# A change to a kernel

A Trainium2 kernel in Tile for eight cores. Each change is traced through the code before it is run; then its result is given, and at the end why.

## The inputs

From the reference program:

~~~python
D_MODEL = 1024
BATCH = 1
SEQ = 2048
DEPTH = 1
CHUNK = 64
MEM_LEN = 256
FOX_HEADS = 8
FOX_HEAD_DIM = 64
FOX_WIDTH = FOX_HEADS * FOX_HEAD_DIM
POOL_WIDTH = D_MODEL - FOX_WIDTH
POOL_WINDOWS = (2, 4, 8, 16)
POOL_GROUPS = len(POOL_WINDOWS)
POOL_GROUP_DIM = POOL_WIDTH // POOL_GROUPS
IN_COLS = 3 * FOX_WIDTH + POOL_WIDTH + FOX_HEADS
MEM_HEADS = 4
MEM_HEAD_DIM = 128
MEM_WIDTH = MEM_HEADS * MEM_HEAD_DIM
D_FF = ((-(-8 * D_MODEL // 3) + 255) // 256) * 256
Q_BLOCK = 128
EPS = 1e-6
kernel_name = "fox_pool_hybrid_encoder"
_drawn_inputs = setup_float32
def setup_float32(seed: int = 0) -> dict:
    key = jax.random.key(0)
    ks = jax.random.split(key, 24)
    f32 = jnp.float32
    D = D_MODEL
    def nrm(k, shape, fan_in):
        return jax.random.normal(k, shape, f32) * (fan_in ** -0.5)
    def gain(k, shape):
        return 1.0 + 0.05 * jax.random.normal(k, shape, f32)
    return {
        "x": jax.random.normal(ks[0], (BATCH, SEQ, D), f32),
        "mem": jax.random.normal(ks[1], (BATCH, MEM_LEN, D), f32),
        "g_mix": gain(ks[2], (DEPTH, D)),
        "w_in": nrm(ks[3], (DEPTH, D, IN_COLS), D),
        "b_forget": 3.0 + 0.5 * jax.random.normal(ks[4], (DEPTH, FOX_HEADS), f32),
        "g_q_fox": gain(ks[5], (DEPTH, FOX_HEAD_DIM)),
        "g_k_fox": gain(ks[6], (DEPTH, FOX_HEAD_DIM)),
        "w_pool": nrm(ks[7], (DEPTH, POOL_GROUPS, POOL_GROUP_DIM, POOL_GROUP_DIM), POOL_GROUP_DIM),
        "pool_scale": gain(ks[8], (DEPTH, POOL_WIDTH)),
        "w_out": nrm(ks[9], (DEPTH, D, D), D),
        "g_mem_q": gain(ks[10], (DEPTH, D)),
        "g_mem_kv": gain(ks[11], (DEPTH, D)),
        "w_mem_q": nrm(ks[12], (DEPTH, D, MEM_WIDTH), D),
        "w_mem_kv": nrm(ks[13], (DEPTH, D, 2 * MEM_WIDTH), D),
        "g_q_mem": gain(ks[14], (DEPTH, MEM_HEAD_DIM)),
        "g_k_mem": gain(ks[15], (DEPTH, MEM_HEAD_DIM)),
        "w_mem_out": nrm(ks[16], (DEPTH, MEM_WIDTH, D), MEM_WIDTH),
        "g_ffn": gain(ks[17], (DEPTH, D)),
        "w_gate_up": nrm(ks[18], (DEPTH, D, 2 * D_FF), D),
        "w_down": nrm(ks[19], (DEPTH, D_FF, D), D_FF),
    }
def setup_float32(seed=0):
    import zlib
    import numpy as np
    out = dict(_drawn_inputs(seed))
    spreads = {}
    factors = {'g_q_fox': 6.075,
     'g_k_fox': 5.966,
     'g_mem_q': 8.0,
     'g_mem_kv': 8.0,
     'g_q_mem': 8.0,
     'g_k_mem': 8.0,
     'g_ffn': 8.0}
    for name, (base, spread) in spreads.items():
        noise = np.random.default_rng([zlib.crc32(name.encode()), seed]).standard_normal(out[name].shape)
        drawn = base * np.exp(spread * noise) if base else spread * noise
        out[name] = __import__('jax').numpy.asarray(drawn.astype(out[name].dtype))
    for name, factor in factors.items():
        out[name] = (out[name] * factor).astype(out[name].dtype)
    return out
def setup_inputs():
    return {k: jnp.asarray(v).astype(jnp.bfloat16) for k, v in setup_float32(0).items()}
~~~

## The kernel

This version passes the check below. Parts that the changes do not touch are left out, as marked.

~~~python
import numpy as np
import ml_dtypes
import concourse.bass as bass
import concourse.tile as tile
from concourse import mybir
from concourse.kernels.custom_comms.mesh import (
    tile_mesh_allgather_device,
    tile_mesh_alltoall_device,
)
BF = mybir.dt.bfloat16
HF = mybir.dt.float16
F32 = mybir.dt.float32
# ... lines 13 to 15 left out
GROUPS = [list(range(8))]
# ... lines 17 to 48 left out
def kernel(tc, ins, outs):
# ... lines 50 to 60 left out
    with (
        tc.tile_pool(name="big", bufs=1) as big,
        tc.tile_pool(name="cst", bufs=1) as cst,
        tc.tile_pool(name="main", bufs=1) as mp,
        tc.tile_pool(name="sm", bufs=3) as sm,
        tc.tile_pool(name="ps", bufs=2, space=bass.MemoryType.PSUM) as ps,
    ):
# ... lines 68 to 93 left out
        for nm, n in (("g_mem_q", 8), ("g_mem_kv", 8), ("g_ffn", 8), ("g_q_mem", 1), ("g_k_mem", 1)):
            nc.gpsimd.dma_start(out=gr[row : row + n, :], in_=ins[nm][0].rearrange("(k p) -> k p", p=128))
# ... lines 96 to 101 left out
        identh, tri, ones = cf[:, 0, :], cf[:, 1, :], cf[:, 2, :]
# ... lines 103 to 105 left out
        band = cst.tile([128, 3, 128], HF, name="bandt")
        nc.gpsimd.dma_start(out=band[:], in_=band_d[bass.ds(pid, 1)].rearrange("o p a b -> p (o a) b"))
        sel = cst.tile([128, 2], F32, name="selt")
        nc.gpsimd.dma_start(out=sel[:], in_=sel_d[bass.ds(pid, 1)].rearrange("o p a -> p (o a)"))
        gB = [big.tile([128, 1024], BF, offset=R0 + 32768 + 2048 * n, name=f"gB{n}") for n in range(2)]
        for n, nm in enumerate(("g_mem_q", "g_ffn")):
            nc.gpsimd.dma_start(out=gB[n][:], in_=ins[nm][:, :].to_broadcast([128, 1024]))
            nc.vector.tensor_scalar(gB[n][:], gB[n][:], 32.0, None, op0=ALU.mult)
        ident, mask_n, mask_t = cb[:, 0, :], cb[:, 1, :], cb[:, 2, :]
        neg_half = cst.tile([128, 16], F32, name="neg_half")
        nc.vector.memset(neg_half[:], -0.5)
        ones_b = cst.tile([128, 2], BF, name="ones_b")
        nc.vector.memset(ones_b[:], 1.0)
        gt = cst.tile([128, 40], F32, name="gt")
        gp = tbank("gp", BF)
        nc.tensor.transpose(gp[:, 0:8], gr[0:8, :], ident[0:8, 0:8])
        nc.vector.tensor_copy(gt[:, 0:8], gp[:, 0:8])
        for k in range(8):
            nc.vector.tensor_scalar(win[:, k, 0:257], winb[:, k, 0:257], gt[:, k : k + 1], None, op0=ALU.mult)
        gp2 = tbank("gp2", BF)
        nc.tensor.transpose(gp2[:, 0:34], gr[:], ident[0:34, 0:34])
        nc.vector.tensor_copy(gt[:, 8:34], gp2[:, 8:34])
        gfox = cst.tile([128, 64], F32, name="gfox")
        nc.vector.scalar_tensor_tensor(gfox[:], gk2[:, 0, :], 0.125, gk2[:, 1, :], op0=ALU.mult, op1=ALU.mult)
        gmem = cst.tile([128, 1], F32, name="gmem")
        nc.vector.scalar_tensor_tensor(gmem[:], gt[:, 32:33], 128.0 ** -0.5, gt[:, 33:34], op0=ALU.mult, op1=ALU.mult)
        bfg32 = cst.tile([128, 1], F32, name="bfg32")
        nc.vector.tensor_copy(bfg32[:], bfg[:])
        kts, qts, v1s, pzs, qns, kns = [], [], [], [], [], []
        for ch in range(4):
            kts.append(big.tile([128, 512], HF, offset=R0 + 18464 + 1024 * ch, name=f"kt{ch}"))
            qts.append(big.tile([128, 512], HF, offset=R0 + 4096 + 1024 * ch, name=f"qt{ch}"))
            v1s.append(big.tile([128, 4, 66], HF, offset=R0 + 22560 + 544 * ch, name=f"v1{ch}"))
            pzs.append(big.tile([128, 4, 128], HF, offset=R0 + 24736 + 1024 * ch, name=f"pz{ch}"))
            qns.append(big.tile([128, 4, 72], HF, offset=R0 + 28832 + 576 * ch, name=f"qn{ch}"))
            nc.vector.memset(kts[ch][:], 0.0)
            nc.vector.memset(qts[ch][:], 0.0)
            nc.gpsimd.memset(v1s[ch][:, :, 64:66], 1.0)
            nc.gpsimd.memset(pzs[ch][:, :, 0:64], 0.0)
            nc.gpsimd.memset(qns[ch][:, :, 64:66], 64.0)
        for n in range(2):
            kns.append(big.tile([128, 4, 72], HF, offset=(T0 + 15616, R0 + 32160)[n], name=f"kn{n}"))
            nc.gpsimd.memset(kns[n][:, :, 66:68], 64.0)
        q2b = [big.tile([128, 128], HF, offset=R0 + 36864 + 256 * n, name=f"q2{n}") for n in range(3)]
        for n in range(3):
            nc.vector.memset(q2b[n][:], 0.0)
        cats = [big.tile([128, 128], HF, offset=R0 + 37632 + 256 * n, name=f"cat{n}") for n in range(2)]
        for n in range(2):
            nc.gpsimd.memset(cats[n][:, 64:128], 0.0)
        lsum = cst.tile([128, 4], F32, name="lsum")
        nc.vector.memset(lsum[:, 0:1], 0.0)
        tasks = []
        def T(eng, dur, fn=None, deps=(), p=0, acq=None, rel=()):
            flat = []
            for d in deps:
                flat += d if isinstance(d, list) else [d]
            tasks.append((eng, dur, fn, [d for d in flat if d is not None], p, acq, rel))
            return len(tasks) - 1
        def order():
            n = len(tasks)
            left = [len(t[3]) for t in tasks]
            users = [[] for _ in range(n)]
            for k, t in enumerate(tasks):
# ... lines 169 to 175 stand in the diff
                best = None
                for k, r in ready.items():
                    eng, dur, fn, deps, p, acq, rel = tasks[k]
                    st = max(r, free.get(eng, 0.0)) if eng else r
                    if acq:
                        if not slots[acq]:
                            continue
                        st = max(st, slots[acq][0] + 150)
                    key = (st // 120, p, k, st)
                    if best is None or key < best:
                        best = key
                assert best is not None, "no bank for any task"
                _, _, k, st = best
                eng, dur, fn, deps, p, acq, rel = tasks[k]
                del ready[k]
                end = st + dur
                if eng:
                    free[eng] = end
                if acq:
                    slots[acq].pop(0)
                for tag in rel:
                    slots[tag].append(end)
                    slots[tag].sort()
                done.append((st, k))
                for u in users[k]:
                    left[u] -= 1
                    if not left[u]:
                        r = 0.0
                        for d in tasks[u][3]:
                            de, ue = tasks[d][0], tasks[u][0]
                            lat = 0 if not de or not ue or de == ue == "PE" else 130 if de == ue else 180
                            r = max(r, ends[d] + lat if d != k else end + lat)
                        ready[u] = r
                ends[k] = end
            assert len(done) == n
            return [k for _, k in sorted(done)]
        ends = {}
        COL = 0.56
        zs_, sqs, zps, lsps, zt = {}, {}, {}, {}, {}
        arrive = [T(None, t) for t in (300, 2900, 5100, 8300, 10400, 12500, 14600, 16600)]
        p1_all = []
        def p1(i, p, deps):
            ch, j = i // 4, i % 4
            xi = xT[i // 2][:, :, (i % 2) * 128 : (i % 2 + 1) * 128]
            def square(v):
                sqs[i] = big.tile([128, 8, 128], BF, offset=T0, bufs=2, tag="sq", name="sq")
# ... lines 222 to 233 left out
            def out():
                if j == 0:
                    zs_[ch] = big.tile([128, 4, 264], F32, tag="zs", offset=T0 + 4096, bufs=2, name="zs")
                nc.scalar.copy(zs_[ch][:, j, 0:258], zps[i][:, 0:258])
            v = j % 2 and ch < 3
            a = arrive[i // 2]
            sq = T("V" if v else "A", 602 if v else 947, lambda: square(v), [a], p, acq="sq")
            m0 = T("PE", 4 * 257 * COL, lambda: mm(0), [a], p, acq="f")
            m1 = T("PE", 4 * 257 * COL, lambda: mm(4), [m0], p)
            m2 = T("PE", 260, ssx, [m1, sq], p, rel=("sq",))
            zt[i] = T("A", 300, out, [m2, deps], p - 5, rel=("f",))
            p1_all.extend([sq, m0, m1, m2, zt[i]])
        fa_end, kt_ok, lsum_ok, logs = {}, {}, {}, []
        def fin(ch, p):
            kn, qn = kns[ch % 2], qns[ch]
# ... lines 249 to 254 left out
            def a1():
                for nm, sh in (("st", [128, 3, 4]), ("ss", [128, 4, 2]), ("em", [128, 4]), ("rr", [128, 3, 4]), ("fz", [128, 4]), ("fa", [128, 4])):
                    v[nm] = sm.tile(sh, F32, tag=nm + "z", bufs=2, name=nm + "z")
                nc.vector.tensor_scalar(v["st"][:, 2, :], zs_[ch][:, :, 257], 1.0 / 1024, EPS, op0=ALU.mult, op1=ALU.add)
                nc.vector.tensor_scalar(v["em"][:], v["st"][:, 2, :], EPS, None, op0=ALU.mult)
            def ak():
                v["kf"] = big.tile([128, 4, 64], F32, tag="kf", offset=T0 + 14592, name="kf")
                nc.gpsimd.tensor_tensor(v["kf"][:], zs_[ch][:, :, 64:128], gfox[:].unsqueeze(1).to_broadcast([128, 4, 64]), op=ALU.mult)
            def a2():
                nc.vector.reduce_sum(v["ss"][:], v["qk2"][:].rearrange("p j (a d) -> p j a d", a=2), axis=AX.X)
            def a3():
                for a in range(2):
                    nc.vector.scalar_tensor_tensor(v["st"][:, a, :], v["ss"][:, :, a], 1.0 / 64, v["em"][:], op0=ALU.mult, op1=ALU.add)
            def a4():
                nc.scalar.activation(v["st"][:], v["st"][:], ACT.Ln)
            def a5():
                nc.scalar.activation(v["rr"][:], v["st"][:], ACT.Exp, scale=-0.5)
# ... lines 272 to 275 left out
            def a8():
                nc.vector.scalar_tensor_tensor(v["fa"][:], v["fz"][:], -1.0, v["fz"][:], op0=ALU.mult, op1=ALU.min)
            def a9():
                nc.scalar.activation(v["fa"][:], v["fa"][:], ACT.Exp)
            def a10():
                nc.scalar.activation(v["fa"][:], v["fa"][:], ACT.Ln, bias=1.0)
            def b0():
                nc.vector.tensor_mul(qn[:, :, 0:64], zs_[ch][:, :, 0:64], rb(0))
            def b1():
                nc.vector.tensor_mul(kn[:, :, 0:64], v["kf"][:], rb(1))
            def b2():
                (nc.gpsimd if ch < 3 else nc.vector).tensor_tensor(v1s[ch][:, :, 0:64], zs_[ch][:, :, 128:192], rb(2), op=ALU.mult)
            def b3():
                (nc.gpsimd if ch < 3 else nc.vector).tensor_tensor(pzs[ch][:, :, 64:128], zs_[ch][:, :, 192:256], rb(2), op=ALU.mult)
            def c0():
                v["lsg"] = sm.tile([128, 5], F32, tag="lsg", bufs=2, name="lsg")
                v["lsp"] = sm.tile([128, 2, 5], HF, tag="lsp", bufs=2, name="lsp")
                nc.vector.tensor_copy(v["lsg"][:, 4:5], lsum[:, ch : ch + 1])
                nc.vector.scalar_tensor_tensor(v["lsg"][:, 0:4], v["fz"][:], 0.0, v["fa"][:], op0=ALU.min, op1=ALU.subtract)
            def c1():
                nc.vector.tensor_copy(v["lsp"][:, 0, :], v["lsg"][:])
            def c2():
                nc.vector.tensor_sub(v["lsp"][:, 1, :], v["lsg"][:], v["lsp"][:, 0, :])
            def c3():
                nc.vector.reduce_sum(lsum[:, ch + 1 : ch + 2], v["lsg"][:], axis=AX.X)
            def d0():
                lsp = v["lsp"]
                v["cp"] = cp = bank("cp")
                for m in range(2):
                    nc.tensor.matmul(cp[:, 0:4], lhsT=tri, rhs=lsp[:, m, 0:4], start=(m == 0), stop=False)
                for m in range(2):
                    for j in range(3):
                        nc.tensor.matmul(cp[:, j + 1 : 4], lhsT=ones, rhs=lsp[:, m, j : j + 1].to_broadcast([128, 3 - j]), start=False, stop=False)
                    nc.tensor.matmul(cp[:, 0:4], lhsT=ones, rhs=lsp[:, m, 4:5].to_broadcast([128, 4]), start=False, stop=(m == 1))
            def d1():
                nc.vector.tensor_scalar(kn[:, :, 64], v["cp"][:, 0:4], -1.0 / 64, None, op0=ALU.mult)
            def d2():
                nc.vector.scalar_tensor_tensor(kn[:, :, 65], v["cp"][:, 0:4], -1.0 / 64, kn[:, :, 64], op0=ALU.mult, op1=ALU.subtract)
            def e0():
                v["kp"] = tbank("kp")
                for j in range(4):
                    nc.tensor.transpose(v["kp"][0:66, 512 + j * 128 : 640 + j * 128], qn[:, j, 0:66], identh)
            def e1():
                for j in range(4):
                    nc.tensor.transpose(v["kp"][0:68, j * 128 : (j + 1) * 128], kn[:, j, 0:68], identh)
            def e2():
                nc.vector.tensor_copy(qts[ch][0:66, :], v["kp"][0:66, 512:1024])
            def e3():
                nc.vector.tensor_copy(kts[ch][0:68, :], v["kp"][0:68, 0:512])
            prev = fa_end.get(ch - 1)
            z = [zt[ch * 4 + j] for j in range(4)]
            A0 = T("A", 520, a0, z + [prev], p)
            A1 = T("V", 200, a1, z + [prev], p)
            AK = T("G", 1200, ak, z + [prev], p)
            A2 = T("V", 602, a2, [A0, A1], p)
            A3 = T("V", 146, a3, [A1, A2], p)
            A4 = T("A", 103, a4, [A3], p)
            A5 = T("A", 103, a5, [A4], p)
            A6 = T("V", 73, a6, [A5], p)
            A7 = T("V", 73, a7, [A6], p)
            A8 = T("V", 73, a8, [A7], p)
            A9 = T("A", 97, a9, [A8], p)
            A10 = T("A", 97, a10, [A9], p)
            B0 = T("V", 335, b0, [A5], p + 1)
            B1 = T("V", 335, b1, [A5, AK, kt_ok.get(ch - 2)], p + 1)
            pe_, pd = ("G", 1200) if ch < 3 else ("V", 335)
            B2 = T(pe_, pd, b2, [A5], p + 3)
            B3 = T(pe_, pd, b3, [A5], p + 4)
            C0 = T("V", 140, c0, [A7, A10, lsum_ok.get(ch - 1)], p)
            C1 = T("V", 71, c1, [C0], p)
            C2 = T("V", 73, c2, [C1], p)
            lsum_ok[ch] = T("V", 73, c3, [C0], p + 2) if ch < 3 else None
            D0 = T("PE", 320, d0, [C2], p, acq="m")
            D1 = T("V", 73, d1, [D0, kt_ok.get(ch - 2)], p)
            D2 = T("V", 73, d2, [D1], p, rel=("m",))
            E0 = T("PE", 290, e0, [B0, D2], p, acq="m")
            E1 = T("PE", 290, e1, [B1, D2, E0], p)
            E2 = T("V", 331, e2, [E0], p)
            E3 = T("V", 331, e3, [E1, E2], p, rel=("m",))
            fa_end[ch] = [B0, B1, B2, B3, C2] + ([lsum_ok[ch]] if ch < 3 else [])
            kt_ok[ch] = [E2, E3]
            p1_all.extend(fa_end[ch] + [A10, C0, D2])
            logs.append(A10)
        sends, recvs = [], []
        for s in range(2):
            sends.append(big.tile([128, 8, 128], HF, offset=R0 + 14368 + 2048 * s, name=f"send{s}"))
            recvs.append(mp.tile([128, 8, 128], HF, name=f"recv{s}"))
        mxs, pcs, op = {}, {}, bank("op", "o")
        pcfree = [0, 1, 2]
        q2_ok, p2_end, fin1_ok, fin2_ok, pv_ok = {}, {}, {}, {}, {}
        def nch(i):
            return i // 4 + 1
        def width(i, c):
            return min(i + 1 - c * 4, 4)
        def attend(i, p):
            ch, j, v = i // 4, i % 4, {}
            last = nch(i) - 1
            def s1(c):
                n = width(i, c)
                if c == 0:
                    v["mx"] = sm.tile([128, 4], F32, tag="mx", bufs=4, name="mx")
                v["s1", c] = b = bank("s1", "a")
                nc.tensor.matmul(b[:, 0 : n * 128], lhsT=qts[ch][:, j * 128 : j * 128 + 128], rhs=kts[c][:, 0 : n * 128], start=True, stop=c != last)
                if c == last:
                    nc.tensor.matmul(b[:, (n - 1) * 128 : n * 128], lhsT=ident, rhs=mask_n, start=False, stop=True)
            def red(c):
                nc.vector.reduce_max(v["mx"][:, c : c + 1], v["s1", c][:, 0 : width(i, c) * 128], axis=AX.X)
            def r0():
                v["nm"] = v["mx"][:, 0:1]
                if last:
                    v["nm"] = sm.tile([128, 1], F32, tag="nm", bufs=4, name="nm")[:]
                    nc.vector.tensor_reduce(v["nm"], v["mx"][:, 0 : last + 1], axis=AX.X, op=ALU.max)
            def r1():
                nc.vector.tensor_scalar(qns[ch][:, j, 66:67], v["nm"], -1.0 / 64, None, op0=ALU.mult)
            def r2():
                nc.vector.scalar_tensor_tensor(qns[ch][:, j, 67:68], v["nm"], -1.0 / 64, qns[ch][:, j, 66:67], op0=ALU.mult, op1=ALU.subtract)
            def t0():
                v["q2p"] = tbank("q2p")
                nc.tensor.transpose(v["q2p"][0:68, 0:128], qns[ch][:, j, 0:68], identh)
            def t1():
                nc.vector.tensor_copy(q2b[i % 3][0:68, :], v["q2p"][0:68, 0:128])
            def s2(c):
                v["s2", c] = b = bank("s2", "b")
                for u in range(width(i, c)):
                    sl = b[:, u * 128 : (u + 1) * 128]
                    diag = c * 4 + u == i
                    nc.tensor.matmul(sl, lhsT=kts[c][:, u * 128 : (u + 1) * 128], rhs=q2b[i % 3][:], start=True, stop=not diag)
                    if diag:
                        nc.tensor.matmul(sl, lhsT=ident, rhs=mask_t, start=False, stop=True)
            def ex(c):
                u = pcfree.pop(0)
                pcs[i, c] = u, big.tile([128, 512], HF, offset=R0 + (8192, 9216, 31136)[u], tag=f"pc{u}", name="pc")
                w = width(i, c) * 128
                nc.scalar.activation(pcs[i, c][1][:, 0:w], v["s2", c][:, 0:w], ACT.Exp)
            o = (i % 2) * 256
            def pv(c):
                u, pc = pcs.pop((i, c))
                for k in range(width(i, c)):
                    nc.tensor.matmul(op[:, o : o + 65], lhsT=pc[:, k * 128 : (k + 1) * 128], rhs=v1s[c][:, k, 0:65], start=(c + k == 0), stop=(c * 4 + k == i))
                pcfree.append(u)
            def f0():
                v["rl"] = sm.tile([128, 1], F32, tag="rl", name="rl")
                nc.vector.reciprocal(v["rl"][:], op[:, o + 64 : o + 65])
            def f1():
                nc.vector.tensor_scalar(cats[i % 2][:, 0:64], op[:, o : o + 64], v["rl"][:], None, op0=ALU.mult)
            def g0():
                v["cp2"] = cp2 = bank("cp2")[:, 0:128]
                nc.tensor.matmul(cp2, lhsT=pzs[ch][:, j, :], rhs=band[:, 2 if i == 0 else 0, :], start=True, stop=False)
                if i:
                    nc.tensor.matmul(cp2, lhsT=pzs[(i - 1) // 4][:, (i - 1) % 4, :], rhs=band[:, 1, :], start=False, stop=False)
                nc.tensor.matmul(cp2, lhsT=cats[i % 2][:], rhs=identh, start=False, stop=True)
            def g1():
                nc.scalar.copy(sends[i // 8][:, i % 8, :], v["cp2"])
            base = [kt_ok[ch], q2_ok.get(i - 3)]
            reds = []
            for c in range(nch(i)):
                n = width(i, c)
                m = T("PE", n * 128 * COL + (75 if c == last else 0), (lambda c=c: s1(c)), base + reds[-1:], p + 2, acq="a")
                reds.append(T("V", n * 133 + 66, (lambda c=c: red(c)), [m], p + 1, rel=("a",)))
            R0_ = T("V", 72, r0, reds, p)
            R1 = T("V", 70, r1, [R0_], p)
            R2 = T("V", 70, r2, [R1], p)
            X0 = T("PE", 75, t0, [R2], p, acq="m")
            q2_ok[i] = T("V", 131, t1, [X0, p2_end.get(i - 3)], p, rel=("m",))
            prev = pv_ok.get(i - 1)
            for c in range(nch(i)):
                n = width(i, c)
                m = T("PE", n * 75 + (75 if c == last else 0), (lambda c=c: s2(c)), [q2_ok[i]], p + 1, acq="b")
                e = T("A", n * 107 + 55, (lambda c=c: ex(c)), [m], p, acq="pc", rel=("b",))
                first = [fin1_ok.get(i - 2), fa_end[c]] if c == 0 else [fa_end[c]]
                prev = T("PE", n * 42, (lambda c=c: pv(c)), [e, prev] + first, p, rel=("pc",))
                p2_end[i] = m
            pv_ok[i] = prev
            F0 = T("V", 71, f0, [prev], p)
            fin1_ok[i] = T("V", 192, f1, [F0, fin2_ok.get(i - 2)], p)
            G0 = T("PE", 225, g0, [fin1_ok[i], fa_end[ch]], p, acq="m")
            fin2_ok[i] = G0
            return T("A", 158, g1, [G0], p, rel=("m",))
        wc = big.tile([128, 8, 1024], HF, offset=W0, name="wc")
        wpl = big.tile([64, 128], BF, offset=T0 + 22176, name="wpl")
        wps = big.tile([128, 128], HF, offset=T0 + 22432, name="wps")
        wcm = big.tile([128, 1024], HF, offset=MO0, name="wcm")
        wof = big.tile([64, 1024], BF, offset=MO0 + 2048, name="wof")
        wop = big.tile([128, 1024], BF, offset=MO0 + 4096, name="wop")
        psc = cst.tile([128, 1], BF, name="psc")
        psc32 = cst.tile([128, 1], F32, name="psc32")
        nc.gpsimd.memset(wps[:, 0:64], 0.0)
        w_out = ins["w_out"][0]
        nc.sync.dma_start(out=wpl[:], in_=ins["w_pool"][0, 0])
        with nc.allow_non_contiguous_dma("scale column"):
            nc.sync.dma_start(out=psc[:], in_=ins["pool_scale"].rearrange("o p -> p o"))
        nc.sync.dma_start(out=wof[:], in_=w_out[bass.ds(pid * 64, 64), :])
        nc.sync.dma_start(out=wop[:], in_=w_out[bass.ds(nc.s_assert_within(pid >> 1, 0, 3) * 128 + 512, 128), :])
        wkvb = big.tile([128, 8, 128], BF, offset=GU0 + 20480, name="wkvb")
        wkv = big.tile([128, 8, 128], HF, offset=GU0 + 26624, name="wkv")
        nc.sync.dma_start(out=wkvb[:], in_=ins["w_mem_kv"][0].rearrange("(k p) c -> p k c", p=128))
        mts = []
        for m in range(2):
            mts.append(big.tile([128, 1024], BF, offset=GU0 + 16384 + 2048 * m, name=f"mt{m}"))
            nc.sync.dma_start(out=mts[m][:], in_=ins["mem"][0, m * 128 : (m + 1) * 128, :])
        kvs = big.tile([128, 2, 128], HF, offset=R0 + 44288, name="kvs")
        kva = big.tile([128, 8, 256], HF, offset=R0 + 38400, name="kva")
        wq = big.tile([128, 8, 512], BF, offset=MQ0, name="wq")
        def fold(p, ev):
            v = {}
            def a0():
                nc.vector.tensor_copy(psc32[:], psc[:])
            def a0g():
                nc.gpsimd.tensor_copy(wcm[0:64, :], wof[:])
            def a1():
                v["tp"] = tbank("tp", BF)
                nc.tensor.transpose(v["tp"][:, 0:64], wpl[:], ident[0:64, 0:64])
            def a2():
                nc.vector.tensor_scalar(wps[:, 64:128], v["tp"][:, 0:64], psc32[:], None, op0=ALU.mult)
            def a3(hf):
                v[hf] = bank("ep", "f")
                nc.tensor.matmul(v[hf][:], lhsT=wps[:], rhs=wop[:, hf * 512 : (hf + 1) * 512], start=True, stop=True)
            def a4(hf):
# ... lines 494 to 496 left out
                else:
                    nc.scalar.copy(dst, v[hf][64:128, :])
# ... lines 499 to 501 left out
            A0G = T("G", 4600, a0g, [ev], p)
            A1 = T("PE", 75, a1, [ev], p, acq="m")
            A2 = T("V", 160, a2, [A0, A1], p, rel=("m",))
            outs_ = []
            for hf in range(2):
                M = T("PE", 300, (lambda hf=hf: a3(hf)), [A2], p, acq="f")
                outs_.append(T("V" if hf else "A", 598 if hf else 478, (lambda hf=hf: a4(hf)), [M], p, rel=("f",)))
            return T(None, 8000, None, [T("G", 1000, a5, outs_ + [A0G], p)])
        def rstd_ops(ss, t, r, n, pool):
            if pool:
                nc.gpsimd.tensor_tensor(r[:, 0:n], t[:, 0:n], neg_half[:, 0:n], op=ALU.pow)
            else:
                nc.scalar.activation(t[:, 0:n], t[:, 0:n], ACT.Ln)
                nc.scalar.activation(r[:, 0:n], t[:, 0:n], ACT.Exp, scale=-0.5)
        def memory(p, ev):
            v = {}
            def w0():
                nc.gpsimd.tensor_tensor(wkv[:], wkvb[:], gt[:, 16:24].unsqueeze(2).to_broadcast([128, 8, 128]), op=ALU.mult)
            mT = big.tile([128, 2, 1024], BF, offset=GU0 + 22528, name="mT")
            W = T("G", 4600, w0, [ev], p)
            res, hold = [], None
            def one(m):
                def sq():
                    junk = big.tile([128, 8, 128], BF, tag="sq", bufs=2, offset=T0, name="junk")
                    for nm in ("ss", "t", "r", "s2", "t2", "r2"):
                        v[nm, m] = sm.tile([128, 1], F32, tag="mem" + nm, bufs=2, name="mem" + nm)
                    nc.scalar.activation(junk[:].rearrange("p a b -> p (a b)"), mts[m][:], ACT.Square, accum_out=v["ss", m][:])
                def t0():
                    nc.vector.tensor_scalar(v["t", m][:], v["ss", m][:], 1.0 / 1024, EPS, op0=ALU.mult, op1=ALU.add)
# ... lines 531 to 540 left out
                def nat():
                    v["nat", m] = big.tile([128, 128], F32, tag="nat", offset=R0 + 43008, name="nat")
                    nc.vector.tensor_scalar(v["nat", m][:], v["zb", m][:, 0:128], v["r", m][:], None, op0=ALU.mult)
# ... lines 544 to 546 left out
                def t2():
                    nc.vector.tensor_scalar(v["t2", m][:], v["s2", m][:], 1.0 / 128, EPS, op0=ALU.mult, op1=ALU.add)
                def kn_():
                    nc.vector.tensor_scalar(v["mkn", m][:], v["nat", m][:], v["r2", m][:], None, op0=ALU.mult)
                def tk():
                    v["tk", m] = tbank("tpk")
                    nc.tensor.transpose(v["tk", m][:, 0:128], v["mkn", m][:], identh)
                def sel0():
                    v["kk", m] = big.tile([128, 128], F32, tag="mkt", offset=R0 + 43520, name="mkt")
                    nc.vector.tensor_scalar(v["kk", m][:], v["tk", m][:, 0:128], gmem[:], sel[:, 0:1], op0=ALU.mult, op1=ALU.mult)
                def sel1():
                    nc.vector.scalar_tensor_tensor(kvs[:, m, :], v["nat", m][:], sel[:, 1:2], v["kk", m][:], op0=ALU.mult, op1=ALU.add)
                S = T("A", 1040, sq, [ev], p, acq="sq", rel=("sq",))
                A = T("V", 70, t0, [S], p)
                B = T("A", 330, lambda: rstd_ops(None, v["t", m], v["r", m], 1, False), [A], p)
                C = T("PE", 600, tr, [ev], p, acq="m")
                D = T("V", 598, cpy, [C], p, rel=("m",))
                M = T("PE", 600, mm, [D, W], p, acq="f")
                N = T("V", 263, nat, [M, B, hold], p, rel=("f",))
                Q = T("A", 250, sq2, [N], p)
                t_ = T("V", 70, t2, [Q], p)
                U = T("A", 330, lambda: rstd_ops(None, v["t2", m], v["r2", m], 1, False), [t_], p)
                K = T("V", 192, kn_, [U], p)
                X = T("PE", 75, tk, [K], p, acq="m")
                Y = T("V", 330, sel0, [X], p, rel=("m",))
# ... lines 572 to 575 left out
            end = len(tasks)
            def ag():
                tile_mesh_allgather_device(tc, kva[:], kvs[:].rearrange("p a b -> p (a b)"), "R P F -> S P R F", replica_groups=GROUPS, stream="kv")
            return T(None, 4000, None, [T("G", 1000, ag, res, p)]), list(range(W, end))
# ... lines 580 to 610 left out
        def chain(s, p, recv, kv_ok, wmo_ok, before):
# ... lines 612 to 614 left out
            def alloc():
                v["h"] = mp.tile([128, 1024], F32, tag="h", bufs=2, name="h")
                for nm, w in (("ss0", 2), ("ss1", 2), ("t0", 1), ("t1", 1), ("r0", 1), ("r1", 1), ("ssq", 4), ("tq", 4), ("rq", 4), ("sums", 4), ("rs", 4)):
                    v[nm] = sm.tile([128, w], F32, tag="ch" + nm, bufs=2, name="ch" + nm)
# ... lines 619 to 629 left out
            def sq(hf, ss):
                junk = mp.tile([128, 512], HF, tag="m5", bufs=2, name="hsq")
                nc.scalar.activation(junk[:], v["h"][:, half(hf)], ACT.Square, accum_out=v[ss][:, hf : hf + 1])
            def norm(w, src):
                def a0():
                    nc.vector.tensor_scalar(v[f"t{w}"][:], v[f"ss{w}"][:, 0:1], v[f"ss{w}"][:, 1:2], 1024 * EPS, op0=ALU.add, op1=ALU.add)
                def a2(hf):
                    if hf == 0:
                        v["hn2"] = mp.tile([128, 1024], HF, tag="hb", bufs=2, name="hn2")
                    nc.vector.scalar_tensor_tensor(v["hn2"][:, half(hf)], v["h"][:, half(hf)], v[f"r{w}"][:, 0:1], gB[w][:, half(hf)], op0=ALU.mult, op1=ALU.mult)
                def a3(hf):
                    if hf == 0:
                        v["tph"] = tbank("tph", tag=tag)
                    for k in range(hf * 4, hf * 4 + 4):
                        nc.tensor.transpose(v["tph"][:, k * 128 : (k + 1) * 128], v["hn2"][:, k * 128 : (k + 1) * 128], identh)
                def a4(hf):
# ... lines 646 to 650 left out
                    else:
                        nc.scalar.copy(dst, v["tph"][:, half(hf)])
                A0 = T("V", 70, a0, src, p)
                A1 = T("G" if pool else "A", 500 if pool else 330, lambda: rstd_ops(None, v[f"t{w}"], v[f"r{w}"], 1, pool), [A0], p)
                out_ = []
                for hf in range(2):
                    A2 = T("V", 600, (lambda: a2(0)) if hf == 0 else (lambda: a2(1)), [A1] + out_[-1:], p)
                    A3 = T("PE", 280, (lambda: a3(0)) if hf == 0 else (lambda: a3(1)), [A2] + out_[-1:], p, acq=None if hf else tag)
                    if hf == 0:
                        c0 = T("A", 478, lambda: a4(0), [A3], p)
                        out_.append(A2)
                    else:
                        c1 = T("V", 331, lambda: a4(1), [A3, c0], p, rel=(tag,))
# ... lines 664 to 669 left out
            def q0():
                v["sq"] = mp.tile([128, 4, 128], F32, tag="p2", bufs=2, name="sqq")
                nc.scalar.activation(v["sq"][:].rearrange("p a b -> p (a b)"), v["mq"][:], ACT.Square)
            def q1():
                nc.vector.reduce_sum(v["ssq"][:], v["sq"][:], axis=AX.X)
            def q2_():
                nc.vector.tensor_scalar(v["tq"][:], v["ssq"][:], 1.0 / 128, EPS, op0=ALU.mult, op1=ALU.add)
# ... lines 677 to 679 left out
            def q5():
                v["tpq"] = tbank("tpq", tag=tag)
                for hh in range(4):
                    nc.tensor.transpose(v["tpq"][:, hh * 128 : (hh + 1) * 128], v["mqn"][:, hh, :], identh)
# ... lines 684 to 703 left out
            def ptr(h2):
                if h2 == 0:
                    v["tpp"] = tbank("tpp", tag=tag)
                for hh in (2 * h2, 2 * h2 + 1):
                    for m in range(2):
                        nc.tensor.transpose(v["tpp"][:, (hh * 2 + m) * 128 : (hh * 2 + m + 1) * 128], v["pm"][:, hh, m * 128 : (m + 1) * 128], identh)
            def pcp(h2):
# ... lines 711 to 715 left out
                else:
                    nc.scalar.copy(dst, v["tpp"][:, half(h2)])
# ... lines 718 to 722 left out
            def moc():
                v["moT"] = mp.tile([128, 4, 128], HF, tag="m5", bufs=2, name="moT")
                nc.scalar.copy(v["moT"][:].rearrange("p a b -> p (a b)"), v["mo"][:])
# ... lines 726 to 732 left out
            def pes(n, cost, f, deps):
                last = None
                for k in range(n):
                    last = T("PE", cost, (lambda k=k: f(k)), deps if k == 0 else [last], p, acq=tag if k == 0 else None)
# ... lines 737 to 739 left out
            for hf in range(2):
                m = pes(4, 560, (lambda k, hf=hf: wo(hf, 2 * k)), [recv, before, prev])
                prev = m
                a = T("V", 602, (lambda hf=hf: add0(hf)), [m], p, rel=(tag,))
                wos.append(a)
                sqs_.append(T("A", 560, (lambda hf=hf: sq(hf, "ss0")), [a] + sqs_[-1:], p))
            hT = norm(0, sqs_)
            m = pes(4, 560, (lambda k: mq(2 * k)), hT)
            a = T("A", 478, q0, [m], p)
            a = T("V", 602, q1, [a], p)
            a = T("V", 70, q2_, [a], p)
            a = T("G" if pool else "A", 950 if pool else 330, lambda: rstd_ops(None, v["tq"], v["rq"], 4, pool), [a], p)
            a = T("V", 602, q4, [a], p, rel=(tag,))
            a = T("PE", 290, q5, [a], p, acq=tag)
            a = T("V", 331, q6, [a], p, rel=(tag,))
            exs = []
            for h2 in range(2):
                m = T("PE", 300, (lambda h2=h2: sc(h2)), [a, kv_ok], p, acq=tag)
                b = T("V", 602, (lambda h2=h2: mx(h2)), [m], p)
                for u in range(2):
                    exs.append(T("A", 460, (lambda h2=h2, u=u: ex(h2, u)), [b] + exs[-1:], p, rel=(tag,) if u else ()))
            r = T("V", 94, rc, exs, p)
            pmul_, cps = None, []
            for h2 in range(2):
                pmul_ = T("V", 600, (lambda h2=h2: pmul(h2)), [r, pmul_], p)
                t = T("PE", 280, (lambda h2=h2: ptr(h2)), [pmul_] + ([t] if h2 else []), p, acq=None if h2 else tag)
                cps.append(T("V" if h2 else "A", 331 if h2 else 478, (lambda h2=h2: pcp(h2)), [t] + cps, p, rel=(tag,) if h2 else ()))
            m = T("PE", 580, mo, cps, p, acq=tag)
            a = T("A", 478, moc, [m], p, rel=(tag,))
            sqs_, prev = [], None
            for hf in range(2):
                m = pes(2, 560, (lambda k, hf=hf: wo2(hf, 2 * k)), [a, wmo_ok, prev])
                prev = m
                b = T("V", 602, (lambda hf=hf: add1(hf)), [m], p, rel=(tag,))
                sqs_.append(T("A", 560, (lambda hf=hf: sq(hf, "ss1")), [b] + sqs_[-1:], p))
# ... lines 775 to 778 left out
        def unit(s, f0, p, deps):
# ... lines 780 to 790 left out
            def th():
                v["th"] = big.tile([128, 256], F32, tag="th", bufs=3, offset=AA0 + 5632, name="th")
                nc.scalar.activation(v["th"][:], v["b"][:, 0:256], ACT.Tanh, scale=0.5)
            def tg():
                v["tg"] = big.tile([128, 256], HF, tag="tg", bufs=3, offset=AA0 + 8704, name="tg")
                nc.vector.scalar_tensor_tensor(v["tg"][:], v["th"][:], 1.0, v["b"][:, 0:256], op0=ALU.add, op1=ALU.mult)
            def at():
                nc.vector.scalar_tensor_tensor(acts[s][:, f0 : f0 + 2, :].rearrange("p a b -> p (a b)"), v["tg"][:], 0.5, v["b"][:, 256:512], op0=ALU.mult, op1=ALU.mult)
            last = None
            for half in range(2):
                for j in range(2):
                    last = T("PE", 535, (lambda half=half, j=j: mm(half, j)), deps if last is None else [last], p, acq=None if half + j else tag)
            a = T("A", 300, th, [last], p)
            a = T("V", 330, tg, [a], p)
            return T("V", 330, at, [a, last], p, rel=(tag,))
        def down(s, p, deps, wd_ok):
            v = {}
            pieces = ((0, 512), (512, 256), (768, 256)) if s else ((0, 512), (512, 512))
            def mm(n, f):
                c0, w = pieces[n]
                if f == 0:
                    v[n] = bank("fo", "m" if n else "o")
                for g in (f, f + 1):
                    nc.tensor.matmul(v[n][:, 0:w], lhsT=acts[s][:, g, :], rhs=wd[g][:, c0 : c0 + w], start=(g == 0), stop=(g == FT - 1))
            def add(n):
                c0, w = pieces[n]
                if n == 0:
                    v["ot"] = mp.tile([128, 1024], BF, tag="hb", bufs=2, name="ot")
                nc.vector.tensor_add(v["ot"][:, c0 : c0 + w], v[n][:, 0:w], states[s]["h"][:, c0 : c0 + w])
            def send(n):
                c0, w = pieces[n]
                land = big.tile([128, 8, w], BF, offset=(MQ0, GU0)[s] + c0 * 16, name=f"land{s}{n}")
                tile_mesh_allgather_device(tc, land[:], v["ot"][:, c0 : c0 + w], "R P F -> S P R F", replica_groups=GROUPS, stream=f"o{s}{n}")
                nc.sync.dma_start(out=out[s * 1024 : (s + 1) * 1024, c0 : c0 + w].rearrange("(r p) c -> p r c", r=8), in_=land[:])
            end = None
            for n in range(len(pieces)):
                last = None
                tag = "m" if n else "o"
                for f in range(0, FT, 2):
                    last = T("PE", pieces[n][1] * 2 * 0.52 + 10, (lambda n=n, f=f: mm(n, f)), (deps if last is None else [last]) + [wd_ok[min(f // 4, 4)]], p + n, acq=None if f else tag)
                a = T("V", 602, (lambda n=n: add(n)), [last], p, rel=(tag,))
                end = T("G", 800, (lambda n=n: send(n)), [a, end], p)
            return end
        for i in range(8):
            p1(i, 10 * i, None)
            if i % 4 == 3:
                fin(i // 4, -200)
        gu0_ok = T(None, 26000)
        fold_ok = fold(130, T(None, 21000))
        kv_ok, mem_all = memory(140, T(None, 22000))
        load_res(0)
        load_wq()
        load_gu(0, 4)
        snd = []
        for i in range(8, 12):
            p1(i, 105 + 10 * (i - 8), None)
        fin(2, -200)
        for i in range(8):
            snd.append(attend(i, 100 + 10 * i))
        def a2a(s):
            tile_mesh_alltoall_device(tc, recvs[s][:], sends[s][:], replica_groups=GROUPS, stream=f"a{s}")
        recvA = T(None, 2500, None, [T("G", 1000, lambda: a2a(0), snd, 0)])
        for i in range(12, 16):
            p1(i, 175 + 10 * (i - 12), None)
        fin(3, -200)
        exp_set = T("A", 1300, lambda: nc.scalar.preload_act_table_set("exp_and_others"), logs + mem_all, -100)
        wmos = []
        def late1():
            wmos.append(big.tile([128, 4, 1024], BF, offset=MO0, name="wmo"))
            load_wmo(recvs[0][0:1, 0, 0:1])
            load_res(1)
        l1 = T(None, 0, late1, [recvA, fold_ok, kv_ok], 0)
        g1 = T(None, 0, lambda: load_gu(4, 8, recvs[0][0:1, 0, 0:1]), [l1] + mem_all, 0)
        g2 = T(None, 0, lambda: load_gu(8, 22, recvs[0][0:1, 0, 0:1]), [g1, fold_ok] + p1_all + mem_all, 0)
        gu_ok = [gu0_ok, T(None, 11000, None, [g1])] + [T(None, 7000 + 6300 * k, None, [g2]) for k in range(1, 5)]
        wmo_ok = T(None, 5500, None, [l1])
        hA, _ = chain(0, 150, [recvA, fold_ok, exp_set], kv_ok, wmo_ok, None)
        snd = []
        for i in range(8, 16):
            snd.append(attend(i, 200 + 20 * (i - 8)))
        recvB = T(None, 2500, None, [T("G", 1000, lambda: a2a(1), snd + [recvA, hA], 0)])
        hB, wos = chain(1, 500, [recvB], kv_ok, wmo_ok, hA)
        lw = T(None, 0, lambda: load_wd(recvs[1][0:1, 0, 0:1]), [recvB, hA] + wos + snd, 0)
        wd_ok = [T(None, 2500 + 3300 * (k + 1), None, [lw]) for k in range(5)]
        ua = [unit(0, f0, 1000 + f0, [hA, gu_ok[f0 // 4]]) for f0 in range(0, FT, 2)]
        da = down(0, 1050, [ua, lw, hB], wd_ok)
        ub = [unit(1, f0, 1100 + f0, [hB, gu_ok[f0 // 4], ua[-1]]) for f0 in range(0, FT, 2)]
# ... lines 878 to 883 stand in the diff
~~~

## The check

Each version is built for the chip and then run in the instruction-level simulator with its race detector on. The run must end, and the outputs must be finite and agree with the reference within bounds. A version can fail by a data race, a semaphore race, a deadlock, NaN or inf, wrong values, a read of memory that it has not written, or a refusal by the build. The simulator fills memory that was never written with NaN and refuses most reads of bytes that still belong to an earlier tile. Tile gives a tile its slot at its first write; tiles of one tag take their slots in the order in which the code first writes them, while other ready work may be reordered; a deadlock over slots is found when the kernel is built.

## Change 1, to the kernel above

~~~diff
--- before.py
+++ after.py
@@ -169,7 +169,7 @@
                 for d in t[3]:
                     users[d].append(k)
             free = {}
-            slots = {"a": [0.0] * 2, "b": [0.0] * 2, "m": [0.0], "f": [0.0] * 2, "o": [0.0], "pc": [0.0] * 3, "sq": [0.0] * 2}
+            slots = {"a": [0.0] * 2, "b": [0.0] * 2, "m": [0.0, 0.0], "f": [0.0] * 2, "o": [0.0], "pc": [0.0] * 3, "sq": [0.0] * 2}
             ready = {k: 0.0 for k in range(n) if not left[k]}
             done = []
             while ready:
@@ -878,6 +878,15 @@
         down(1, 1300, [ub, da], wd_ok)
         E = mybir.EngineType
         with tc.manual_schedule(engines={E.PE, E.Activation, E.DVE}):
-            for k in order():
+            od = order()
+            import collections
+            bu = collections.Counter()
+            for k in od:
+                t = tasks[k]
+                if t[0]: bu[int((ends[k]) // 10000), t[0]] += t[1] / 10000
+            print("MODEL end %.1f" % (max(ends.values()) / 1000), "recvA %.1f hA %.1f recvB %.1f hB %.1f kv %.1f fold %.1f P1 %.1f snd %.1f ua %.1f ub %.1f" % tuple(max(ends[q] for q in (z if isinstance(z, list) else [z])) / 1000 for z in (recvA, hA, recvB, hB, kv_ok, fold_ok, p1_all, snd, ua, ub)))
+            for w in range(20):
+                print("MODEL", w * 10, " ".join("%s %.2f" % (e, bu[w, e]) for e in ("PE", "V", "A", "G")))
+            for k in od:
                 if tasks[k][2]:
                     tasks[k][2]()
~~~

### Trace

1. The diff, hunk by hunk.
   - In `order()`, the planner's `slots["m"]` goes from `[0.0]` to `[0.0, 0.0]`. It touches pool tag "m" only as the plan counts it, and so the order in which the PE, Activation and DVE work is written.
   - At the end, `order()` is stored in `od`, a Counter is filled from `tasks` and `ends`, two kinds of MODEL lines are printed, and the issue loop walks `od`. No buffer is touched.

2. The printing. Can it raise an error? `ends` gets an entry for every task because `ends[k] = end` runs for each task popped and `assert len(done) == n` follows. The first format has ten `%.1f` fields after "end", and the tuple has ten members: recvA, hA, recvB, hB, kv_ok, fold_ok, p1_all, snd, ua, ub. Lists pass through `max`, and integers are wrapped in `[z]`. `p1_all` holds task indices only, because `fa_end` adds `lsum_ok[ch]` only for `ch < 3`. The loop over `od` calls each function once, as before. This hunk closes.

3. What the plan promises. `order()` admits a task with `acq` only if `slots[acq]` is not empty, and gives the slot back at the end of the task carrying `rel`. The order is then replayed under `manual_schedule(engines={E.PE, E.Activation, E.DVE})`, so those three queues keep the written sequence. Before the change, the next "m" acquirer started at least 150 after the last "m" reader had ended. Every reader of tile n therefore stood before the first write of tile n+1.

4. How many real "m" banks are there? The body of `bank`/`tbank` is left out, and the diff does not touch it. The Trainium skill's PSUM page gives 8 banks of 2 KiB per partition. `tbank` is used to column 1024 of a 2-byte type (`v["kp"][0:66, 512 + j * 128 : ...]` up to 1024), which is 2 KiB. A "bank" is used to column 512 of fp32, also 2 KiB. The old table gives a 2 + b 2 + m 1 + f 2 + o 1 = 8, the full memory. A second "m" bank would make 9, and no other tag was reduced in the table. So "m" has one real slot on this arithmetic, and the new plan counts a bank that is not there.

5. Is a surplus planned slot only a stall? Take two "m" tiles in a row whose readers remain in order. In `down(1, ...)`, pieces n=1 and n=2 both use "m", at priorities 1301 and 1302. The n=1 chain of eleven PE tasks has latency 0 between PE tasks and the lower p, so n=2 waits unless a weight delay opens a gap. `add(1)` then precedes `add(2)` on V. In the unbroken case n=2's first matmul waits for `add(1)`, which has all it needs. That pattern only stalls.

6. Can an older tile's reader be written after a reader of the newer tile on the same queue? Take `memory` and `attend`, which overlap in the plan. `C = T("PE", 600, tr, [ev], p, acq="m")` has p = 140, and `D = T("V", 598, cpy, [C], p, rel=("m",))` reads it. The body of `tr` is left out, but its acquire and release are printed. `X0 = T("PE", 75, t0, [R2], p, acq="m")` of an attend with i < 8 has p = 100 + 10i, and its reader is `q2_ok[i]` on V, 131 long.
   - Let C end at time e. D is ready at e + 180.
   - With the second planned slot, X0 starts at e and ends at e + 75. Its copy `t1` is ready at e + 255.
   - V is often in a `red` of `n * 133 + 66`, 598 for n = 4. If that ends at e + 300, both D and `t1` have st = e + 300, and the key `(st // 120, p, k, st)` picks `t1` for i < 4, since 100 to 130 is below 140.
   - DVE then holds `t1`, then D.

7. That order on the real machine with one slot. X0's transpose is the first write of `q2p` and waits until the tile of C is released. The release waits for D. D stands behind `t1` on the DVE queue. `t1` waits for X0. This is a closed cycle: X0 → D → `t1` → X0. Under the old table X0 could not be placed before D had ended, so the cycle could not form.

8. The same with `fin`, whose p is -200. X0 of some attend ends at e, and `t1` is ready at e + 180. `D0 = T("PE", 320, d0, [C2], p, acq="m")` takes the second planned slot and ends at e + 320. `D1` is ready at e + 500. If a 598-long `red` holds V until about e + 600, D1 at -200 beats `t1` at 100 or more. D1 waits for the `cp` matmuls, these wait for `q2p`'s release, and that sits behind D1 in `t1`. Here too the cycle closes. `fin(1)`, `fin(2)` and `fin(3)` all run beside attends.

9. Is there a PE-only variant? `E0` acquires "m" for `kp`, and `E1` writes the same tile later. Another "m" writer between them would block PE before E1. E1 has p = -200, its inputs B1 and D2 are mostly done by then, and PE-to-PE latency is 0, so it usually follows E0 at once. This variant is possible but not shown. Steps 6 and 8 do not need it.

10. Are other resources upset? `pcfree.pop(0)` and `pcfree.append(u)` run in the written order, and the planned "pc" slots stay at 3, so no empty pop arises. `zs`, `kf` and `sq` keep their dependencies, and `q2b`, `cats` and `op` keep theirs in `base`, `p2_end`, `fin1_ok` and `fin2_ok`. Data order stays with the semaphores that Tile generates, so an early slot request becomes a wait and neither a race nor stale bytes.

11. Weighing. The printing is harmless. The planner now keeps two "m" tiles live where the eight-bank count leaves one. There are 16 attends with two "m" uses each, four `fin` passes with two, and the memory and fold chains, at priorities from -200 upward on a busy V queue. An inversion as in step 6 or 8 is very likely in at least one place, and one is enough. The slot cycle would be met when the kernel is built. The remaining doubt is the unprinted bank helper and the exact planned times.

Verdict before the run: it deadlocks (chance of passing: 7 in 100).

### Result

The version deadlocked.

~~~text
concourse.bass_interp.DeadlockException: Deadlock detected!
Tile land00_2550 (needed by I-2553, InstRemoteDMABroadcastHostgenTriggerAnt from custom_comms/mesh.py::135) is waiting for a slot of tag 'offset=151552 bytes=8192 bufs=1 align_bytes=32' of pool 'big' (bufs=1); all of that tag's slots are held by wq_281.
Tile cp2_685 (needed by I-686, InstMatmult from kernel.py::423) is waiting for a slot of tag 'm' of pool 'ps' (bufs=1); all of that tag's slots are held by kp_673.
Tile land10_3040 (needed by I-3043, InstRemoteDMABroadcastHostgenTriggerAnt from custom_comms/mesh.py::135) is waiting for a slot of tag 'offset=0 bytes=8192 bufs=1 align_bytes=32' of pool 'big' (bufs=1); live tiles on the bytes of that tag's free slots: gu0_286.
Tile land11_3073 (needed by I-3076, InstRemoteDMABroadcastHostgenTriggerAnt from custom_comms/mesh.py::135) is waiting for a slot of tag 'offset=8192 bytes=4096 bufs=1 align_bytes=32' of pool 'big' (bufs=1); live tiles on the bytes of that tag's free slots: gu0_286.
Tile wdb_2134 (needed by I-2143, InstDMACopy from kernel.py::604) is waiting for a slot of tag 'offset=135168 bytes=12288 bufs=1 align_bytes=32' of pool 'big' (bufs=1); live tiles on the bytes of that tag's free slots: wc_252.
If the tiles on a line above must be live at the same time, raise bufs= for their tag or give some of them another tag.
If tiles on the same bytes must be live at the same time, give one of them other bytes, for example with offset= or a larger ring window.
Core 0, ins I-687, InstMatmult from kernel.py::426 deadlocked waiting for instruction I-686, InstMatmult from kernel.py::423 to start in instruction I-687
Core 0, ins I-689, InstMatmult from kernel.py::414 deadlocked waiting for instruction I-687, InstMatmult from kernel.py::426 to start in instruction I-689
Core 0, ins I-690, InstMatmult from kernel.py::414 deadlocked waiting for instruction I-689, InstMatmult from kernel.py::414 to start in instruction I-690
[cut]
~~~

## Why change 1 failed

Another version passed the same check. Against the failing version (the hunks that bear on the fault; 9 others are left out):

~~~diff
--- before.py
+++ after.py
@@ -169,7 +169,7 @@
                 for d in t[3]:
                     users[d].append(k)
             free = {}
-            slots = {"a": [0.0] * 2, "b": [0.0] * 2, "m": [0.0, 0.0], "f": [0.0] * 2, "o": [0.0], "pc": [0.0] * 3, "sq": [0.0] * 2}
+            slots = {"a": [0.0] * 2, "b": [0.0] * 2, "m": [0.0], "f": [0.0] * 2, "o": [0.0], "pc": [0.0] * 3, "sq": [0.0] * 2}
             ready = {k: 0.0 for k in range(n) if not left[k]}
             done = []
             while ready:
~~~

The planner now counts two "m" banks where the pool has one. `"m": [0.0, 0.0]` lets `order()` start a second "m" acquirer before the first tile's last reader, and `manual_schedule` fixes that order on PE, Activation and DVE. The message gives the tag as `bufs=1`.

The holder is `kp_673`, which `e0` acquires and `rel=("m",)` on `E3` gives back. The waiter is `cp2_685`, whose first writer is I-686, the `pzs` matmul of `g0`. The next matmul of that group is I-687. The source lines 423 and 426, with none at the `if i:` matmul between them, suggest attend 0. PE stops there, and I-689 and I-690, from the `pv` line, queue behind it.

For the cycle to close, `kp`'s release must depend on that stopped work. Likely either `e1` stands behind `g0` on PE, or `e2` or `e3` stands on DVE behind work that waits for the stopped matmuls. The cut message does not say which. The `land` and `wdb` lines are likely followers, since later work never runs.

The rule comes from the code and the message: a planned slot count above the real bufs can fix an order that waits on itself. Restoring `"m": [0.0]` cures it, because each "m" tile is then planned only after the last reader of the one before.

On a chip. The build stops while the instructions are being ordered, so no program exists and nothing reaches a chip.

The trace in hindsight. Steps 3 and 4 decided it: `order()` replays a plan with a bank that is not there, and the message confirms one slot for "m". Step 4 reached that from the sum of the slot table, with the bank helper left out.

The cycles worked out in steps 6 and 8 are not the reported pair; their times were assumed, and the message shows neither. Step 9 came nearest: it names `kp` held between `E0` and `E1` while another "m" writer blocks PE, but set it aside on the guess that `E1` "usually follows E0 at once". The result shows `kp` held against `cp2`, without naming the closing edge. Step 10's view that an early slot request turns into a wait fits the message.

To carry over. When a change raises a slot count in a planner that fixes engine order, compare it with the real bufs of that tag, and look for a tile whose later writer or reader can be placed behind another first write of the tag.
